# A change to a kernel

A Trainium2 kernel in Tile. Each change is traced through the code before it is run; then its result is given, and at the end why.

## The inputs

From the reference program:

~~~python
D_MODEL = 1024
BATCH = 1
SEQ = 512
DEPTH = 2
N_A_LAYERS = DEPTH // 2
N_B_LAYERS = DEPTH - N_A_LAYERS
HEAD_DIM = 64
MIX_WIDTH = D_MODEL
MEM_HEADS = 4
MEM_WIDTH = MEM_HEADS * HEAD_DIM
MAIN_WIDTH = MIX_WIDTH - MEM_WIDTH
CHUNK = 128
A_GROUPS = 6
A_GROUP_DIM = MAIN_WIDTH // A_GROUPS
FOX_HEADS = MAIN_WIDTH // HEAD_DIM
Q_BLOCK = 128
N_MEM = 256
D_FF = -(-8 * D_MODEL // (3 * 256)) * 256
RMS_EPS = 1e-6
LN_EPS = 1e-5
FORGET_BIAS = 4.0
kernel_name = "yoco_gmlp_fox_memory_hybrid"
_drawn_inputs = setup_inputs
def setup_inputs(seed: int = 0) -> dict:
    key = jax.random.key(seed)
    ks = jax.random.split(key, 24)
    f32 = jnp.float32
    def dense(k, shape, fan_in):
        return jax.random.normal(k, shape, f32) * (fan_in ** -0.5)
    def gain(k, shape):
        return 1.0 + 0.05 * jax.random.normal(k, shape, f32)
    x = jax.random.normal(ks[0], (BATCH, SEQ, D_MODEL), f32)
    mem = jax.random.normal(ks[1], (BATCH, N_MEM, D_MODEL), f32)
    w_shared_kv = jnp.concatenate([
        dense(ks[19], (D_MODEL, 2 * MAIN_WIDTH), D_MODEL),
        0.1 * dense(ks[20], (D_MODEL, FOX_HEADS), D_MODEL)], axis=-1)
    return {
        'x': x,
        'mem': mem,
        'ln_mix_pre': gain(ks[2], (DEPTH, D_MODEL)),
        'ln_mix_post': gain(ks[3], (DEPTH, D_MODEL)),
        'ln_ffn_pre': gain(ks[4], (DEPTH, D_MODEL)),
        'ln_ffn_post': gain(ks[5], (DEPTH, D_MODEL)),
        'ln_mem': gain(ks[6], (DEPTH, D_MODEL)),
        'w_mem_kv': dense(ks[7], (DEPTH, D_MODEL, 2 * MEM_WIDTH), D_MODEL),
        'w_out': dense(ks[8], (DEPTH, MIX_WIDTH, D_MODEL), MIX_WIDTH),
        'w_ffn_gate': dense(ks[9], (DEPTH, D_MODEL, D_FF), D_MODEL),
        'w_ffn_up': dense(ks[10], (DEPTH, D_MODEL, D_FF), D_MODEL),
        'w_ffn_down': dense(ks[11], (DEPTH, D_FF, D_MODEL), D_FF),
        'w_in_a': dense(ks[12], (N_A_LAYERS, D_MODEL, 2 * MAIN_WIDTH + MEM_WIDTH), D_MODEL),
        'w_spatial': dense(ks[13], (N_A_LAYERS, A_GROUPS, CHUNK, CHUNK), CHUNK),
        'b_spatial': 1.0 + 0.05 * jax.random.normal(ks[14], (N_A_LAYERS, A_GROUPS, CHUNK), f32),
        'ln_v_g': gain(ks[15], (N_A_LAYERS, MAIN_WIDTH)),
        'ln_v_b': 0.02 * jax.random.normal(ks[16], (N_A_LAYERS, MAIN_WIDTH), f32),
        'ln_shared': gain(ks[17], (D_MODEL,)),
        'w_shared_kv': w_shared_kv,
        'b_forget': FORGET_BIAS + 0.1 * jax.random.normal(ks[18], (FOX_HEADS,), f32),
        'w_in_b': dense(ks[21], (N_B_LAYERS, D_MODEL, MAIN_WIDTH + MEM_WIDTH), D_MODEL),
    }
def setup_inputs(seed=0):
    import zlib
    import numpy as np
    out = dict(_drawn_inputs(seed))
    spreads = {}
    factors = {'ln_mem': 5.18,
     'ln_v_b': 5.969,
     'b_forget': 28.472,
     'b_spatial': 2.788,
     'ln_v_g': 4.021,
     'ln_shared': 8.0}
    for name, (base, spread) in spreads.items():
        noise = np.random.default_rng([zlib.crc32(name.encode()), seed]).standard_normal(out[name].shape)
        drawn = base * np.exp(spread * noise) if base else spread * noise
        out[name] = jnp.asarray(drawn.astype(out[name].dtype))
    for name, factor in factors.items():
        out[name] = (out[name] * factor).astype(out[name].dtype)
    return out
~~~

## The kernel

This version passes the check below. Parts that the changes do not touch are left out, as marked.

~~~python
from contextlib import ExitStack, contextmanager
from itertools import cycle
import concourse.bass as bass
import concourse.tile as tile
from concourse import mybir
from concourse._compat import with_exitstack
F32 = mybir.dt.float32
F32R = mybir.dt.float32r
BF16 = mybir.dt.bfloat16
AF = mybir.ActivationFunctionType
ALU = mybir.AluOpType
AX = mybir.AxisListType
PSUM = bass.MemoryType.PSUM
P = 128
T = 512
D = 1024
KT = 8
TB = T // P
NMEM = 256
# ... lines 20 to 27 left out
WIDE = 256 + HEADS
# ... lines 29 to 33 left out
def hybrid(ctx: ExitStack, tc: tile.TileContext, i: dict, out: bass.AP):
# ... lines 35 to 38 left out
    tp = ctx.enter_context(tc.tile_pool(name="temps", bufs=4))
    wp = ctx.enter_context(tc.tile_pool(name="weights", bufs=4))
    sp = ctx.enter_context(tc.tile_pool(name="small", bufs=8))
    pp = ctx.enter_context(tc.tile_pool(name="psum", bufs=3, space=PSUM))
    hp = ctx.enter_context(tc.tile_pool(name="rows", bufs=1))
    dp = ctx.enter_context(tc.tile_pool(name="scratch", bufs=1, space=bass.MemoryType.DRAM))
    n_of = {}
    last_load, last_exp, last_split, last_hi, last_turn = ([None] for _ in range(5))
    def name(s):
        n_of[s] = n_of.get(s, 0) + 1
        return f"{s}_{n_of[s]}"
    def act(s, dt=F32R, shape=(P, T)):
        return ap.tile(list(shape), dt, tag="a", name=name(s))
# ... lines 52 to 65 left out
    for _ in range(9):
# ... lines 67 to 96 left out
    def pair_of_parts(n=512, aside=False):
        if aside:
            return act("whi"), act("wlo")
        return tuple(wp.tile([P, 2 * WIDE], F32R, tag=t, name=name("w" + t), bufs=8)[:, :n] for t in ("hi", "lo"))
    def cut(pair, w):
        return [(pair[0][:, d : d + w], pair[1][:, d : d + w]) for d in range(0, pair[0].shape[1], w)]
    def raw_tile():
        return wp.tile([P, 1024], F32, tag="raw", name=name("raw"), bufs=4)
    def loaded(src, raw=None):
        raw = raw_tile() if raw is None else raw
        load(raw, src)
        return raw
    def prepared(src, shape, eng=None):
        raw = wp.tile([P, 1024], F32, tag="raw", name=name("raw"), bufs=4)
        n = shape[0] * shape[1]
        dst = raw[:, :n].rearrange("p (a b) -> p a b", a=src.shape[1]) if len(src.shape) == 3 else raw[:, :n]
        load(dst, src)
        return weight_parts(raw, shape, eng)
    def weight_parts(raw, shape, eng=None):
        n = shape[0] * shape[1]
        parts = []
        for d in range(0, n, 512):
            pair = pair_of_parts(min(512, n - d))
            split(raw[:, d : min(d + 512, n)], *pair, eng)
            parts += cut(pair, shape[1])
        return parts
    two_sums, to_sum, credit, last_pow, last_scale = {}, [], [0, 0], [], []
    def load(dst, src):
        last_load[0] = nc.sync.dma_start(dst, src)
        credit[1] += credit[0]
        if credit[1] >= 1:
            credit[1] -= 1
            sums_ahead()
    def sums_ahead():
        if not to_sum:
            return
        w, layer, m = to_sum.pop(0)
        both = two_sums[w, layer, m] = dp.tile([P, 1040], F32, tag=name("sums"), name=name("sums"))[:, :1024]
        with behind(last_load[0]):
            if w == "w_out":
                four = both.rearrange("p (m k c) -> p m k c", m=4, k=2)
                c = slice(256 * m, 256 * m + 128)
                for dh in range(2):
                    nc.sync.dma_start(four[:, :, dh, :],
                                      i[w][layer, 4 * dh : 4 * dh + 4, :, c].rearrange("m p c -> p m c"))
                more = i[w][layer, 4:8, :, 256 * m : 256 * m + 256].rearrange("m p c -> p m c")
                G.dma_start(both.rearrange("p (m c) -> p m c", m=4), more, accum_op=ALU.add)
            elif w == "w_down":
                four = both.rearrange("p (m k c) -> p m k c", m=4, k=2)
                for dh in range(2):
                    nc.sync.dma_start(four[:, :, dh, :],
                                      i[w][layer, 4 * dh : 4 * dh + 4, :, m, :].rearrange("m p c -> p m c"))
                more = i[w][layer, 4:8, :, m : m + 2, :].rearrange("m p k c -> p m (k c)")
                with behind(*(last_pow if m == 2 else ())):
                    G.dma_start(both.rearrange("p (m c) -> p m c", m=4), more, accum_op=ALU.add)
            else:
# ... lines 153 to 171 stand in the diff
    def token_products(o, x, w, tb, start, stop):
        c = slice(tb * P, (tb + 1) * P)
        mm3(o.rearrange("p (m c) -> p m c", c=P), (x[0][:, c], x[1][:, c]), w, start, stop)
    def mm3(o, w, x, start, stop, more=False):
        PE.matmul(o, w[0], x[0], start=start, stop=False, skip_group_check=more)
        PE.matmul(o, w[0], x[1], start=False, stop=False, skip_group_check=more)
        return PE.matmul(o, w[1], x[0], start=False, stop=stop, skip_group_check=more)
    def group(ws, xs, cols, tags, nk=KT, what="ps", after={}, lag=0):
        c0, c1 = cols
        outs = [ps(t, (P, c1 - c0), s=what) for t in tags]
        def step(b, k):
            return mm3(outs[b], ws[b][k], (xs[k][0][:, c0:c1], xs[k][1][:, c0:c1]), k == 0, k == nk - 1)
        last = len(ws) - 1
        for k in range(nk):
            for b in range(last):
                end = step(b, k)
            for x in range(0 if k == lag else k, k + 1) if k >= lag else ():
                end = step(last, x)
            if k in after:
                with behind(end):
                    after[k]()
        return outs
    def queue(blocks):
        fs, loads = [], {}
        for load, some in blocks:
            loads.setdefault(max(len(fs) - 3, 0), []).append(load)
            fs += some
        def run(n):
            for f in (*loads.get(n, ()), fs[n]):
                f()
        return [lambda n=n: run(n) for n in range(len(fs))]
    def take(pieces, n):
        some = pieces[:n]
        del pieces[:n]
        return some
    @contextmanager
    def behind(*some):
        with ExitStack() as stack:
            for x in some:
                stack.enter_context(tc.issue_after(x.ins))
            yield
    def later(src_dst):
        with tc.issue_after(last_load[0].ins):
            for dst, src in src_dst:
                nc.sync.dma_start(dst, src)
    def split(src, hi, lo, eng=None):
        last_hi[0] = A.copy(hi, src)
        last_split[0] = last_hi[0], (eng or V).tensor_sub(lo, src, hi)
    def scaled_parts(src, g, hi, lo):
        last_hi[0] = A.activation(hi, src, AF.Copy, scale=g)
        return V.scalar_tensor_tensor(out=lo, in0=src, scalar=g, in1=hi, op0=ALU.mult, op1=ALU.subtract)
# ... lines 223 to 227 left out
    class Norm:
# ... lines 229 to 239 left out
        def finish(self, cols):
# ... lines 241 to 244 left out
            for tb in tbs:
                some = self.sums(tb, cols)
# ... lines 247 to 251 left out
        def sums(self, tb, cols):
# ... lines 253 to 260 left out
    class PairNorm(Norm):
# ... lines 262 to 273 left out
        def sums(self, tb, cols):
# ... lines 275 to 279 left out
    def normed_parts(block, k, cols, hi, lo):
        c0, c1 = cols
        return scaled_parts(h[:, k, c0:c1], gain(block, k), hi[:, c0:c1], lo[:, c0:c1])
    def parts(s):
        return [(act(f"{s}hi"), act(f"{s}lo")) for _ in range(KT)]
# ... lines 285 to 287 left out
    def load_mem():
        tiles = [plain("mem", (P, 2, NMEM)) for _ in range(KT // 2)]
        for k2, t in enumerate(tiles):
            nc.sync.dma_start(t, i["mem"][:, 2 * k2 : 2 * k2 + 2, :])
        return tiles
# ... lines 293 to 307 left out
    def mem_inputs(layer, memt):
        xs = []
        for k in range(KT):
            t = act("mparts", shape=(P, 2, NMEM))
            scaled_parts(memt[k // 2][:, k % 2, :], gain(G_MEM + layer, k), t[:, 0, :], t[:, 1, :])
            xs.append((t[:, 0, :], t[:, 1, :]))
        return xs
    def mem_project(layer, xs, wk):
        keys = []
        wv = [prepared(i["w_mem_v"][layer, kh], (4, 256)) for kh in range(2)]
        for m in range(2):
# ... lines 319 to 321 left out
            for j in range(2):
                own, other = rows(j)
                both = act("memk", shape=(P, 2, NMEM))
                A.copy(both[own, 0, :], kf[own, :])
                V.tensor_sub(both[own, 1, :], kf[own, :], both[own, 0, :])
                if layer:
                    G.dma_start(both[other, :, :].bitcast(F32), both[own, :, :].bitcast(F32))
                else:
                    A.copy(both[other, 0, :], kf[own, :])
                    V.tensor_sub(both[other, 1, :], kf[own, :], both[own, 0, :])
                keys.append(both)
        vals = []
        for mt in range(2):
# ... lines 335 to 341 left out
            vals.append(act("memv", shape=(P, MH, 2, 64)))
            split(vf.rearrange("p (a b) -> p a b", a=MH), vals[mt][:, :, 0, :], vals[mt][:, :, 1, :])
        return keys, vals
    def store(src, mixed, m):
        mixed[m] = act("mixedhi"), act("mixedlo")
        split(src, *mixed[m])
    joined = {}
    def join(o, mixed, m, j, whole=None):
        own, _ = rows(j)
# ... lines 351 to 357 left out
        if j:
            return (lambda: whole(m, joined[m])) if whole else lambda: split(joined[m], *mixed[m])
    class Softmax:
# ... lines 361 to 374 left out
        def turn(self, n, pieces):
            tr = ps("tr", s="tr")
            hi, lo = temp("pT", dt=F32R), temp("pT", dt=F32R)
# ... lines 378 to 380 left out
            split(tr[:, :w], hi[:, :w], lo[:, :w])
            last_turn[0] = last_hi[0]
            self.tr[n] = hi, lo
# ... lines 384 to 408 left out
    class FoxHead(Softmax):
# ... lines 410 to 414 left out
        def logits(self, tb):
            qa, qc, ka, kc = self.parts
# ... lines 417 to 447 left out
    def attend(heads, before={}, between={}):
# ... lines 449 to 451 left out
        for n, u in enumerate(list(heads) + [None]):
# ... lines 453 to 456 left out
            for what in steps:
# ... lines 458 to 463 left out
                elif what[0] in "SN":
                    if u:
                        (u.logits if what[0] == "S" else u.norm)(x)
                elif r and x in r.blocks:
                    rest = (r.transpose if what[0] == "T" else r.values)(x)
                    if rest:
                        late.append(rest)
# ... lines 471 to 474 left out
    def mem_heads(layer, q, mixed, whole=None):
        heads = [MemHead(layer, pr, j, q, mixed, whole) for pr in range(2) for j in range(2)]
        return heads
    def layer_a():
        a = parts("a")
        pre = Norm()
        wq, w0 = ([], []), []
        raws = [wp.tile([P, 1024], F32, tag="raw", name=name("raw"), bufs=4) for _ in range(4)]
        def some_weights(raw, src, half, parts, w):
            c = slice(512 * half, 512 * half + 512)
            last_load[0] = nc.sync.dma_start(raw[:, c], src[:, c])
            pair = pair_of_parts()
            split(raw[:, c], *pair)
            parts.extend(cut(pair, w))
        def first_rows():
            pair = pair_of_parts()
            w = raws[2][:, :512]
# ... lines 492 to 496 left out
            for k in range(2):
                hi, lo = (t[:, 256 * k : 256 * k + 256] for t in pair)
                with behind(*ends):
                    V.tensor_copy(hi, w[:, 256 * k : 256 * k + 256])
                    V.tensor_sub(lo, w[:, 256 * k : 256 * k + 256], hi)
                ends = [normed_parts(G_MIX_PRE, k, cols, *a[k]) for cols in ((FULL,) if k else HALVES)]
            w0.extend(cut(pair, 256))
        def query_weights(m, half):
            some_weights(raws[m], i["w_a_q"][m], half, wq[m], P)
        def first_value_weights(n):
            some_weights(raws[2 + n // 2], i["w_a_v"][0, n // 2], n % 2, w0, 256)
# ... lines 508 to 549 left out
        def value_block(j):
            w, o = [], []
            def load():
                for kh in range(2):
                    w.extend(prepared(i["w_a_v"][j, kh], (4, 256)))
            def piece(tk, kh):
                if kh == 0:
                    o.append(ps("mm", (P, 256), s="v"))
# ... lines 558 to 564 left out
            return load, [lambda tk=tk, kh=kh: piece(tk, kh) for tk in range(TB) for kh in range(2)]
        with tc.tile_pool(name="sgu", bufs=1) as lp:
# ... lines 567 to 584 left out
            qf = [plain("q") for _ in range(2)]
# ... lines 586 to 594 left out
            q = [(act("q"), act("q")) for _ in range(2)]
            for f, pair in zip(qf, q):
                stacked(f, FULL, pair)
            mem_kv.append(mem_project(0, xs, wk))
# ... lines 599 to 604 left out
            wsf = wp.tile([P, 1024], F32, tag="raw", name="wsf", bufs=4)
# ... lines 606 to 610 left out
            def spatial_parts():
                for g in range(0, NG, 2):
                    both = wp.tile([P, 2 * WIDE], F32R, tag="hi" if g else "lo", name=name("whi"), bufs=8)[:, :512] \
                        .rearrange("p (a b c) -> p a b c", a=2, b=2)
                    split(wsf[:, g * P : (g + 2) * P].rearrange("p (a c) -> p a c", a=2), both[:, :, 0, :], both[:, :, 1, :])
                    two_ws.append(both)
                    ws.extend(both[:, n] for n in range(2))
            def spatial_bias():
# ... lines 619 to 621 left out
                for n, both in enumerate(two_ws):
                    o = ps("lg", (P, 2, P), s="rows")
                    for part in range(2):
                        PE.matmul(o, tri[:, 384:], both[:, :, part, :], start=part == 0, stop=part == 1)
# ... lines 626 to 635 left out
            def gate_weights(n):
                while len(wu) < min(n, NG):
                    wu.append(prepared(i["w_a_u"][len(wu)], (KT, P)))
            def gate_piece(k):
                if k == 0:
                    gate_weights(1)
                    gate.append(ps("mm"))
                mm3(gate[0], wu[0][k], a[k], k == 0, k == KT - 1)
            def gate_inputs(m):
                gate_weights(m + 2)
                [o] = group([wu[m]], a, FULL, ["lg"]) if m else gate
                us.append(plain("u"))
# ... lines 648 to 650 left out
            to_sum.extend(("w_out", 0, q) for q in range(2))
            pairs = OutPairs(0)
            between[1].append(sums_ahead)
            between[2].append(sums_ahead)
            between[1].append(spatial_parts)
            between[3].append(spatial_bias)
            between[4] = [lambda k=k: gate_piece(k) for k in range(KT)]
            attend(mem_heads(0, q, mixed, pairs.whole), between=between)
# ... lines 659 to 670 left out
            def normed(j):
                for tp2 in range(2):
                    vt = vg[j, tp2]
                    for n in range(2):
                        tk = 2 * tp2 + n
                        if n:
                            A.activation(vt[:, n, :], vt[:, n, :], AF.Identity, bias=nb[:, tk : tk + 1],
                                         scale=rv[:, tk : tk + 1])
                        else:
                            V.tensor_scalar(out=vt[:, n, :], in0=vt[:, n, :], scalar1=mv[:, tk, 0:1],
                                            scalar2=rv[:, tk : tk + 1], op0=ALU.subtract, op1=ALU.mult)
                    hi, lo = act("vhi", shape=(P, 2, 256)), act("vlo", shape=(P, 2, 256))
                    split(vt, hi, lo)
                    vp[j, tp2] = (hi, lo)
            def spatial(g):
                t = temp("s", (P, TB, P))
                c = slice((g % 2) * P, (g % 2 + 1) * P)
                for tp2 in range(2):
                    o = ps("mm", (P, 2, 2, P), s="s")
                    hi, lo = vp[g // 2, tp2]
                    for n in range(2):
                        PE.matmul(o[:, n], hi[:, n, c], ws[g], start=True, stop=False)
                        PE.matmul(o[:, n, 1, :], lo[:, n, c], ws[g][:, 0, :], start=False, stop=True)
                    two = t[:, 2 * tp2 : 2 * tp2 + 2, :]
                    V.scalar_tensor_tensor(out=two, in0=o[:, :, 0, :], scalar=vcols[:, g : g + 1],
                                           in1=bsp[:, g, :].unsqueeze(1).to_broadcast([P, 2, P]),
                                           op0=ALU.mult, op1=ALU.add)
                    V.scalar_tensor_tensor(out=two, in0=o[:, :, 1, :], scalar=vcols[:, g : g + 1], in1=two,
                                           op0=ALU.mult, op1=ALU.add)
                t2 = temp("sgu")
                V.tensor_mul(t2, t.rearrange("p a b -> p (a b)"), us[g])
                if g < 2:
                    pairs.whole(g, t2)
                else:
                    store(t2, mixed, g)
            to_sum.extend(("w_gate", 0, 6 + 2 * j) for j in range(8))
            credit[0] = 0.5
            gate_inputs(0)
            stats()
            gate_inputs(1)
            normed(0)
            gate_inputs(2)
            normed(1)
            normed(2)
# ... lines 715 to 722 stand in the diff
            for g in range(3, NG):
                spatial(g)
                for f in take(more, 5 if g < NG - 1 else 4):
                    f()
        return mix_tail(0, mixed, pairs.ys)
    def tail_of(xs, load, ys, eps=None, last=False, turned_sign=False):
        ws, tail_split = {}, [None]
        nk = len(xs)
        ss, v, r = small("ss", 12), small("v"), small("r")
        def tail(tb, halfway=None, ahead=None):
            if not ws:
                for dh in range(2):
                    for kp in range(nk // 2):
                        ws[kp, dh] = load(kp, dh, dh == 1)
                tail_split[0] = last_split[0]
            c = slice(tb, tb + 1)
            final = last and tb == TB - 1
            two = small("two", 1) if final else None
            with_gain = [temp("yg") for _ in range(2)] if final else None
            at = [(0, 0, 4), (1, 0, 2), (1, 2, 4)] if final else [(0, 0, 4), (1, 0, 4)]
            for n, (dh, m0, m1) in enumerate(at):
                o = ps("lg" if dh and m0 == 0 else "mm", s="y")
                cols = slice(m0 * P, m1 * P)
                for k in range(nk):
                    w = [part[:, m0:m1, :] for part in ws[k // 2, dh][k % 2]]
                    token_products(o[:, cols], xs[k], w, tb, k == 0, k == nk - 1)
                y = ys[tb][dh][:, cols]
                (V.tensor_sub if turned_sign and dh else V.tensor_add)(y, o[:, cols], y)
                junk = temp("sq", (P, T), "sq", 3, BF16)
                one = ss[:, 3 * tb + n : 3 * tb + n + 1]
                if final and n == len(at) - 1:
                    V.tensor_tensor_reduce(out=junk[:, cols], in0=y, in1=y, scale=1.0 / D, scalar=two,
                                           op0=ALU.mult, op1=ALU.add, accum_out=v[:, c])
                    rows = ps("lg", s="rows")
                    for k in range(4):
                        PE.transpose(rows[:, k * P : (k + 1) * P], h[:, k, tb * P : (tb + 1) * P], ident)
                    o = ps("mm", s="idle")
                    for x in range(8):
                        PE.transpose(o[:, x % 4 * P : (x % 4 + 1) * P], ident, ident)
# ... lines 762 to 768 left out
                elif n == len(at) - 1:
# ... lines 770 to 783 left out
                return
            first = ahead() if ahead else ()
            def scale():
                with behind(*first):
                    for y in ys[tb]:
                        A.activation(y, y, AF.Copy, scale=r[:, c])
            if ahead:
                return scale
            scale()
        return tail, ys, tail_split
    def turned(ys, k, tbs, out):
        for n, tb in enumerate(tbs):
            PE.transpose(out[:, n * P : (n + 1) * P], ys[tb][k // 4][:, k % 4 * P : (k % 4 + 1) * P], ident)
    def residual(o, k, cols, post):
        c0, c1 = cols
        V.scalar_tensor_tensor(out=h[:, k, c0:c1], in0=o, scalar=gain(post, k), in1=h[:, k, c0:c1],
                               op0=ALU.mult, op1=ALU.add)
    def out_part(layer, mixed):
        ys = [[None] * 2 for _ in range(TB)]
        def block(dh):
            w, o = [], []
            def load():
                for kp in range(2):
                    w.extend(out_weights(layer, kp, dh))
            def piece(tb, n):
                if n == 0:
                    o.append(ps("mm", s="y"))
                for k in range(2 * n, 2 * n + 2):
                    token_products(o[tb], mixed[ORDER[k]], w[k], tb, k == 0, k == 3)
                if n == 1:
                    ys[tb][dh] = plain("y")
                    A.copy(ys[tb][dh], o[tb])
            return load, [lambda tb=tb, n=n: piece(tb, n) for tb in range(TB) for n in range(2)]
        return ys, [block(dh) for dh in range(2)]
    class OutPairs:
        ORDERED = (0, 2, 3, 1, 6, 5, 4)
        def __init__(self, layer):
            self.layer, self.waiting, self.pairs = layer, {}, []
            self.ys = [[None] * 2 for _ in range(TB)]
# ... lines 823 to 830 stand in the diff
            flat = lambda x: x.rearrange("p a b -> p (a b)")
            t = temp("tsum")
            one = act("mixedhi"), act("mixedlo")
            split(u1, *one)
            V.tensor_sub(t[:, left], u1[:, right], u0[:, right])
            V.tensor_sub(u0[:, right], u0[:, left], u0[:, right])
            V.scalar_tensor_tensor(out=t[:, right], in0=u0[:, right], scalar=-1.0, in1=u1[:, right],
                                   op0=ALU.mult, op1=ALU.subtract)
            zero = act("mixedhi"), act("mixedlo")
            split(u0, *zero)
            V.scalar_tensor_tensor(out=u1[:, left], in0=t[:, right], scalar=-1.0, in1=u1[:, left],
                                   op0=ALU.mult, op1=ALU.subtract)
            both, last = (flat(p()), flat(p())), p()
            split(t, *both)
            split(u1[:, left], last[:, 0], last[:, 1])
            half = lambda pair, c: tuple(x[:, c] for x in pair)
            self.pairs.append({0: half(zero, left), 6: half(zero, right), 2: half(one, left), 5: half(one, right),
                               1: half(both, left), 3: half(both, right), 4: (last[:, 0], last[:, 1])})
# ... lines 849 to 869 stand in the diff
                V.tensor_add(r["a11"], r["a21"], r["a11"])
            elif n == 5:
                V.tensor_add(r["a12"], r["a11"], r["a12"])
            src = r[{0: "a11", 1: "s3", 2: "a12", 3: "a11", 4: "a22", 5: "a12", 6: "a21"}[n]]
            w = pair_of_parts()
            split(src, *(x.rearrange("p (m c) -> p m c", c=P) for x in w))
            return w
        def product(self, n, q, w):
            bank = {0: "x", 3: "x", 6: "x", 5: "x", 2: "z", 1: "y", 4: "y"}[n]
            first = n in (0, 2, 1)
            if first and q == 0:
                self.o[bank] = [ps("tr" if bank == "x" else "lg", s="y") for _ in range(2)]
            for t in range(2):
                x = self.pairs[q][n]
                tokens = slice(t * P, (t + 1) * P)
                mm3(self.o[bank][t], tuple(part[:, tokens] for part in x), w, first and q == 0, False, True)
                if q:
                    self.tap(n, t, self.o[bank][t])
        def tap(self, n, t, o):
            ys = self.ys
            if n in (0, 3, 6):
                kept = self.o[n, t] = act("kept", F32)
                A.copy(kept, o)
            if n == 5:
                ys[2 + t][0] = plain("y")
                A.copy(ys[2 + t][0], o)
            elif n in (2, 4, 6):
                tb, dh = {2: (t, 0), 4: (t, 1), 6: (2 + t, 1)}[n]
                ys[tb][dh] = plain("y")
                V.tensor_add(ys[tb][dh], self.o["y"][t] if n == 6 else o, self.o[{2: 0, 4: 3, 6: 6}[n], t])
        def pieces(self):
            order = [(n, q) for n in self.ORDERED for q in range(2)]
            ready = {}
            def begin():
                for x in range(3):
                    ready[x] = self.weights(*order[x])
            def run(x):
                if x + 3 < len(order):
                    ready[x + 3] = self.weights(*order[x + 3])
                self.product(*order[x], ready.pop(x))
            return begin, [lambda x=x: run(x) for x in range(len(order))]
    def mix_tail(layer, mixed, ys):
# ... lines 912 to 918 stand in the diff
        h0, h1 = HALVES
        xs = {} if scaled is not None else parts("xs")
        def turn(half, pairs):
            cols = HALVES[half]
            c0, c1 = cols
            for j in pairs:
                tr = ps("tr", s="yt")
                for x in range(2):
                    turned(ys, 2 * j + x, (2 * half, 2 * half + 1), tr[:, 256 * x : 256 * x + 256])
                for x in range(2):
                    residual(tr[:, 256 * x : 256 * x + 256], 2 * j + x, cols, post)
                    if scaled is None:
                        normed_parts(pre, 2 * j + x, cols, *xs[2 * j + x])
                if scaled is not None:
                    scaled[j, half] = plain("hs", (P, 2, 256))
                    awaited = half == 0 and j == 3
                    if awaited:
                        xs[j, half] = [act(f"xs{n}", shape=(P, 2, 256)) for n in ("hi", "lo")]
                        for x in range(2):
                            scaled_parts(h[:, 2 * j + x, c0:c1], gain(pre, 2 * j + x),
                                         *(t[:, x, :] for t in xs[j, half]))
                    for x in range(2):
                        to, of, by = scaled[j, half][:, x, :], h[:, 2 * j + x, c0:c1], gain(pre, 2 * j + x)
                        if awaited:
                            V.tensor_scalar_mul(to, of, by)
                        else:
                            A.activation(to, of, AF.Copy, scale=by)
                    if not awaited:
                        xs[j, half] = pair_parts("xs", scaled[j, half])
                nnorm.pair(j, cols)
            return last_hi
        def inputs(half):
            if scaled is not None:
                return [tuple(t[:, k % 2, :] for t in xs[k // 2, half]) for k in range(KT)]
            c0, c1 = HALVES[half]
            return [tuple(t[:, c0:c1] for t in xs[k]) for k in range(KT)]
        for tb in range(3):
            tail(tb)
        turn(0, range(2))
# ... lines 958 to 974 left out
    def pair_parts(s, src, room=None):
        hi, lo = room or [act(f"{s}{n}", shape=(P, 2, 256)) for n in ("hi", "lo")]
        split(src, hi, lo)
        return hi, lo
    def combined(xs, scaled, xp):
        t3, d2, t4 = [], [], []
        for j in range(2):
# ... lines 982 to 984 left out
            t3.append(pair_parts("t3", b12))
            V.scalar_tensor_tensor(out=b22, in0=b11, scalar=-1.0, in1=b22, op0=ALU.mult, op1=ALU.subtract)
            d2.append(pair_parts("d2", b22))
            V.scalar_tensor_tensor(out=b21, in0=b22, scalar=-1.0, in1=b21, op0=ALU.mult, op1=ALU.subtract)
            t4.append(pair_parts("t4", b21, [xp.tile([P, 2, 256], F32R, tag="t4", name=name("t4")) for _ in range(2)]))
        def end():
            for j in range(2):
                split(scaled[j, 0], *xs[j, 1])
        halves = lambda pairs: [tuple(t[:, x, :] for t in p) for p in pairs for x in range(2)]
        quadrant = lambda j, half: halves([xs[j, half], xs[j + 1, half]])
        return (quadrant(0, 0), halves(t3), quadrant(2, 0), halves(d2), halves(t4), quadrant(2, 1), quadrant(0, 1)), end
    class Seven:
        def __init__(self, xs, w, layer, m, tag, rows, room=None, raws=None):
            raws = raws or raw_tile
            self.xs, self.tag, self.rows, self.room = xs, tag, rows, room
            self.parts = {}
            if (w, layer, m) in two_sums:
                both, raw = loaded(two_sums[w, layer, m], raws()), loaded(i[w][layer, m], raws())
                self.s3, self.a21 = both[:, :512], both[:, 512:]
                self.a22 = temp("a22")
                nc.sync.dma_start(self.a22, i[w][layer, m + 1, :, 512:])
                self.summed = True
            else:
                raw, more = loaded(i[w][layer, m], raws()), loaded(i[w][layer, m + 1], raws())
                self.a21, self.a22 = more[:, :512], more[:, 512:]
                self.summed = False
            self.a11, self.a12 = raw[:, :512], raw[:, 512:]
        def form(self, n):
            a11, a12, a21, a22 = self.a11, self.a12, self.a21, self.a22
            if n == 7:
                if not self.summed:
                    self.s3 = temp("s3")
                    with behind(last_split[0][1]):
                        V.tensor_add(self.s3, a11, a21)
                        V.tensor_add(a21, a21, a22)
                return self.s3
            if n == 6:
                V.tensor_add(a11, a21, a11)
            elif n == 3:
                V.tensor_add(a12, a11, a12)
            return {1: a11, 2: a12, 3: a12, 4: a22, 5: a21, 6: a11}[n]
        def product(self, o, x, n, more=False):
            pair = pair_of_parts()
            split(self.form(n), *pair)
            for k, w in enumerate(cut(pair, P)):
                mm3(o, w, self.xs[x][k], k == 0 and not more, k == KT // 2 - 1, more)
        def run(self, n):
# ... lines 1032 to 1038 left out
            elif n == 7:
# ... lines 1040 to 1042 left out
            elif n == 6:
                self.product(self.p, 3, 6, True)
                A.copy(self.s2[:, left], self.p)
            elif n == 4:
                self.product(self.q[:, left], 4, 4, True)
            elif n == 2:
                self.product(self.x, 2, 2, True)
                A.copy(self.s1[:, left], self.x)
            elif n == 5:
# ... lines 1052 to 1059 left out
    class Down:
        def __init__(self, layer, k, u0, u1, t):
            self.layer, self.k, self.u0, self.u1, self.t = layer, k, u0, u1, t
            self.parts = {}
        def form(self, n):
            left, right = (slice(*c) for c in HALVES)
            u, c = {0: (self.u0, left), 1: (self.t, left), 2: (self.u1, left), 3: (self.t, right),
                    4: (self.u1, left), 5: (self.u1, right), 6: (self.u0, right)}[n]
            tag, bufs = ("acc", 2) if n == 2 else ("p", 6)
            both = self.parts[n] = tp.tile([P, 2, 256], F32R, tag=tag, name=name("ff"), bufs=bufs)
            split(u[:, c], both[:, 0], both[:, 1])
        def sums(self):
# ... lines 1072 to 1083 left out
        def weights(self, which, raws=None):
            raws = raws or raw_tile
            four = lambda t: t.rearrange("p (m c) -> p m c", m=4)
            sums = four(two_sums["w_down", self.layer, self.k]) if which else None
            if which == 0:
                self.a12 = four(temp("a12"))
                nc.sync.dma_start(self.a12, self.block(0, 1))
            elif which == 1:
                raw, t = four(raws()), four(temp("t"))
                src = i["w_down"][self.layer, :4, :, self.k : self.k + 2, :].rearrange("m p k c -> p m (k c)")
                last_load[0] = nc.sync.dma_start(raw, src)
                last_load[0] = nc.sync.dma_start(t, sums[:, :, P:])
                self.a11, self.a12, self.a21 = raw[:, :, :P], raw[:, :, P:], t
            else:
                raw = raws()
                self.s3, self.a22 = four(raw[:, :512]), four(raw[:, 512:])
                last_load[0] = nc.sync.dma_start(self.s3, sums[:, :, :P])
                last_load[0] = nc.sync.dma_start(self.a22, self.block(1, 1))
        def product(self, n, o, start, stop):
            if n == 3:
                V.tensor_add(self.a11, self.a21, self.a11)
            elif n == 5:
                V.tensor_add(self.a12, self.a11, self.a12)
            src = {0: "a11", 1: "s3", 2: "a12", 3: "a11", 4: "a22", 5: "a12", 6: "a21"}[n]
            if n not in self.parts:
                self.form(n)
            both = self.parts.pop(n)
            w = pair_of_parts()
            split(getattr(self, src), *(x.rearrange("p (m c) -> p m c", c=P) for x in w))
            for t in range(2):
                tokens = slice(t * P, (t + 1) * P)
                mm3(o[t], (both[:, 0, tokens], both[:, 1, tokens]), w, start, stop, True)
    def feed_forward(layer, phase, xp, meanwhile=None):
# ... lines 1117 to 1120 left out
        def hidden(gate, up, f, cols):
# ... lines 1122 to 1129 left out
            split(ff[:, :n], f[0][:, c0:c1], f[1][:, c0:c1])
        fs = [(act("fhi"), act("flo")) for _ in range(2)]
# ... lines 1132 to 1143 left out
        kept_h = dp.tile([P, KT, T], F32, tag=name("rows"), name=name("rows"))
# ... lines 1145 to 1149 left out
        ys = [[None] * 2 for _ in range(TB)]
        kept_y = dp.tile([TB, 2, P, T], F32, tag=name("plain"), name=name("plain"))
        kept = [ps("tr", s="x") for _ in range(2)]
        for tb, dh in [(t, d) for d in range(2) for t in range(2)] + [(t, d) for t in (2, 3) for d in range(2)]:
# ... lines 1154 to 1165 left out
        def places():
            j = len(downs)
            downs.append(Down(layer, 2 + 2 * j, act("u", F32), plain("u"),
# ... lines 1169 to 1174 left out
        def up_rows(row, u, some):
            if row:
                V.scalar_tensor_tensor(out=u, in0=u, scalar=-1.0, in1=gates[1], op0=ALU.mult, op1=ALU.mult)
                if not some:
                    downs[-1].form(2)
            else:
                V.tensor_mul(u, u, gates[0])
            if some:
                split(u, *some[row])
            elif not row:
                downs[-1].sums()
        def sets(m, some=None):
            sums_ahead()
            yield Seven(xs, "w_gate", layer, m, "mm", gate_rows, raws=more_raws if m == 4 else None)
# ... lines 1189 to 1196 left out
        before = lambda: None
# ... lines 1198 to 1219 left out
        o = {0: [ps("mm", s="p") for _ in range(2)], 3: [ps("lg", s="p") for _ in range(2)]}
        one, two, aside = [], [], []
        def tap(n):
            for t in range(2):
                x, y = o[n][t], ys[t]
                z = ys[2 + t]
                if n == 0:
                    one.append(act("ua", F32))
                    A.copy(one[t], x)
                    y[0] = act("ya", F32)
                    V.tensor_add(y[0], x, aside[t])
                elif n == 3:
                    V.tensor_add(one[t], x, one[t])
                elif n == 6:
                    two.append(act("ub", F32))
                    V.tensor_add(two[t], x, one[t])
                elif n == 5:
                    z[0] = act("yb", F32)
                    V.tensor_add(z[0], x, two[t])
                elif n == 1:
# ... lines 1240 to 1258 left out
        for t in range(2):
            aside.append(temp("aside", tag="acc", bufs=2))
            A.copy(aside[t], kept[t])
        first_pass(1, (5,))
        o[6] = [ps("tr", s="p") for _ in range(2)]
# ... lines 1264 to 1267 left out
        o.update({1: [ps("mm", s="q") for _ in range(2)], 4: [ps("lg", s="q") for _ in range(2)]})
# ... lines 1269 to 1285 left out
        fs = [(act("fhi"), act("flo")) for _ in range(4)]
        before = None
# ... lines 1288 to 1308 left out
        return tail_of(fs, lambda kp, dh, aside: down_weights(layer, 18 + 2 * kp, dh, aside), ys, eps, layer == 1, True)
    def layer_b(phase, fp):
        bnorm = PairNorm()
        r4b = bnorm.r4
        qm = [(act("q"), act("q")) for _ in range(2)]
        qs = [plain("q") for _ in range(6)]
# ... lines 1315 to 1330 left out
        def shared_inputs(k0, k1):
            for k in range(k0, k1):
                s_act.append((act("shi"), act("slo")))
                normed_parts(G_SHARED, k, FULL, *s_act[k])
        def pair_block(src, xs, use):
            w, o = [], []
            def load():
                w.extend(prepared(src, (KT, P)))
            def piece(n):
                if n == 0:
                    o.append(ps("mm", s="qk"))
# ... lines 1342 to 1345 left out
            return load, [lambda n=n: piece(n) for n in range(4)]
        def query_block(m):
            return pair_block(i["w_b_q"][m], a, lambda o: queries(m, o, FULL))
        def key_block(m):
            def use(o):
                keys.append(act("k", F32))
# ... lines 1352 to 1358 left out
        def wide_weights(kh):
            raw = loaded(i["w_v"][0, kh])
            if kh == 0:
                later([(wf, i["w_f"]), (bf, i["b_f"].partition_broadcast(P))])
            parts = []
            for x in range(2):
                hi, lo = (t.rearrange("p (a b) -> p a b", a=2) for t in pair_of_parts(2 * WIDE))
                split(raw[:, 512 * x : 512 * x + 512].rearrange("p (a b) -> p a b", a=2),
                      hi[:, :, :256], lo[:, :, :256])
                k = 4 * kh + 2 * x
                split(wf[:, k : k + 2, :], hi[:, :, 256:], lo[:, :, 256:])
                parts += [(hi[:, n, :], lo[:, n, :]) for n in range(2)]
            return parts
        def value_block(j):
            w, o = [], []
            n = WIDE if j == 0 else 256
            def load():
                for kh in range(2):
                    w.extend(prepared(i["w_v"][j, kh], (4, 256)) if j else wide_weights(kh))
            def piece(tk, kh):
                if kh == 0:
                    o.append(ps("mm", (P, n), s="v"))
# ... lines 1381 to 1390 left out
            return load, [lambda tk=tk, kh=kh: piece(tk, kh) for tk in range(TB) for kh in range(2)]
# ... lines 1392 to 1395 left out
        def logarithms():
# ... lines 1397 to 1407 left out
            gates["parts"] = fsmall("lfh", F32R), fsmall("lfl", F32R)
            split(lf, *gates["parts"])
# ... lines 1410 to 1419 left out
        qcs, kcs = [[act(s) for _ in range(2)] for s in ("qc", "kc")]
# ... lines 1421 to 1423 left out
        def pair_split(pr):
            pair["q"], pair["k"] = pair_of_parts(), pair_of_parts()
            split(qs[pr], *pair["q"])
            split(keys[pr], *pair["k"])
        def head_sums(u, n):
            _, qc, _, kc = u.parts
            G.dma_start(qc[66:68, :].bitcast(F32), cc[n : n + 33 : 32, :].bitcast(F32))
            G.dma_start(kc[64:66, :].bitcast(F32), cc[64 + n : 64 + n + 33 : 32, :].bitcast(F32))
        def head_parts(u, n):
            own, other = rows(u.j)
            qc, kc = qcs[n % 2], kcs[n % 2]
            u.parts = qa, qc, ka, kc = act("qa"), qc, act("ka"), kc
# ... lines 1436 to 1441 left out
        heads, before = [], {}
        for n in range(HEADS):
            pr, j = divmod(n, 2)
            u = FoxHead(pr, j, split_vals[pr % 2], mixed)
            def values(u=u):
                for t2 in range(2):
                    src = vals[u.pr // 2, t2][:, :, (u.pr % 2) * P : (u.pr % 2 + 1) * P]
                    dst = u.vals[:, 2 * t2 : 2 * t2 + 2]
                    split(src.rearrange("p a (b c) -> p a b c", b=2), dst[:, :, :, 0, :], dst[:, :, :, 1, :])
            make = lambda u=u, n=n: head_parts(u, n)
            before[n - 1] = [make] if j else [lambda pr=pr: pair_split(pr), make, values]
            heads.append(u)
# ... lines 1454 to 1458 left out
        for tb in range(TB):
            n = T - tb * P
            for x, part in enumerate(gates["parts"]):
# ... lines 1462 to 1482 left out
    def memory():
        xs = mem_inputs(1, load_mem())
        yield
        mem_kv.append(mem_project(1, xs, mem_key_weights(1)))
        yield
    gain_rows = []
    def end_gains():
# ... lines 1490 to 1493 left out
        for dh in range(2):
            gain_rows.append(plain("gr"))
            nc.sync.dma_start(gain_rows[dh], row[4 * dh : 4 * dh + 4, :].rearrange("m c -> (m c)").partition_broadcast(P))
        yield
    with tc.tile_pool(name="ffn0", bufs=4) as xp:
# ... lines 1499 to 1501 left out
    with tc.tile_pool(name="ffn1", bufs=4) as xp:
        tail, ys, _ = feed_forward(1, phase, xp, end_gains())
# ... lines 1504 to 1528 left out
    for tb in range(TB):
        parts = iter((range(4), range(4, 8)))
        done = lambda: give(tb - 1, next(parts))
        tail(tb, done if tb == TB - 1 else None)
        for some in parts if tb else ():
# ... lines 1534 to 1541 left out
def kernel(**inputs):
# ... lines 1543 to 1553 left out
    arrays = {
# ... lines 1555 to 1562 left out
        "w_out": stack(lambda w: flat(_blocks(w)[:, :, ORDER]), x["w_out"]),
# ... lines 1564 to 1586 left out
~~~

## The check

Each version is built for the chip and then run in the instruction-level simulator with its race detector on. The run must end, and the outputs must be finite and agree with the reference within bounds. A version can fail by a data race, a semaphore race, a deadlock, NaN or inf, wrong values, a read of memory that it has not written, or a refusal by the build. The simulator fills memory that was never written with NaN and refuses most reads of bytes that still belong to an earlier tile. Tile gives a tile its slot at its first write; tiles of one tag take their slots in the order in which the code first writes them, while other ready work may be reordered; a deadlock over slots is found when the kernel is built.

## Change 1, to the kernel above

~~~diff
--- before.py
+++ after.py
@@ -153,19 +153,28 @@
                 nc.sync.dma_start(both.rearrange("p (a c) -> p a c", a=2),
                                   i[w][layer, m : m + 2, :, :512].rearrange("a p c -> p a c"))
                 G.dma_start(both, i[w][layer, m + 1], accum_op=ALU.add)
-    def moving_pair(src, aside=False):
+    def moving_pair(src, aside=False, apart=False):
+        parts = []
+        if apart:
+            raws = [act("raw", F32).rearrange("p (m c) -> p m c", m=4) for _ in range(2)]
+            for x in range(2):
+                load(raws[x], src[:, :, x * P : x * P + P])
+            for raw in raws:
+                hi, lo = (t.rearrange("p (m c) -> p m c", m=4) for t in pair_of_parts(aside=aside))
+                split(raw, hi, lo)
+                parts.append((hi, lo))
+            return parts
         raw = wp.tile([P, 1024], F32, tag="raw", name=name("raw"), bufs=4)
         load(raw.rearrange("p (m c) -> p m c", m=4), src)
         four = raw.rearrange("p (m k c) -> p m k c", m=4, k=2)
-        parts = []
         for x in range(2):
             hi, lo = (t.rearrange("p (m c) -> p m c", m=4) for t in pair_of_parts(aside=aside))
             split(four[:, :, x, :], hi, lo)
             parts.append((hi, lo))
         return parts
-    def out_weights(layer, kp, dh, aside=False):
+    def out_weights(layer, kp, dh, aside=False, apart=False):
         return moving_pair(i["w_out"][layer, 4 * dh : 4 * dh + 4, :, 256 * kp : 256 * kp + 256]
-                           .rearrange("m p c -> p m c"), aside)
+                           .rearrange("m p c -> p m c"), aside, apart)
     def down_weights(layer, k, dh, aside=False):
         return moving_pair(i["w_down"][layer, 4 * dh : 4 * dh + 4, :, k : k + 2, :]
                            .rearrange("m p k c -> p m (k c)"), aside)
@@ -715,8 +724,10 @@
             for m in range(3, NG):
                 if m == 4:
                     pairs.load_first()
+                    pairs.forms(6)
                 spatial(m - 3)
                 gate_inputs(m)
+            pairs.forms(0)
             pairs.load_more()
             begin, more = pairs.pieces()
             begin()
@@ -823,8 +834,8 @@
             self.raws, self.o = {}, {}
         def whole(self, m, f):
             self.waiting[m] = f
-            if m % 2:
-                self.form(self.waiting[m - 1], f)
+        def forms(self, m):
+            self.form(self.waiting[m], self.waiting[m + 1])
         def form(self, u0, u1):
             left, right = (slice(*c) for c in HALVES)
             p = lambda: tp.tile([P, 2, 256], F32R, tag="p", name=name("ff"), bufs=6)
@@ -849,21 +860,17 @@
         def load_first(self):
             four = lambda t: t.rearrange("p (m c) -> p m c", m=4)
             for q in range(2):
-                raw = raw_tile()
+                raw, both = raw_tile(), raw_tile()
                 load(four(raw), i["w_out"][self.layer, :4, :, 256 * q : 256 * q + 256].rearrange("m p c -> p m c"))
-                self.raws[q] = {"a11": four(raw)[:, :, :P], "a12": four(raw)[:, :, P:]}
+                load(both, two_sums["w_out", self.layer, q])
+                self.raws[q] = {"a11": four(raw)[:, :, :P], "a12": four(raw)[:, :, P:],
+                                "s3": four(both)[:, :, :P], "a21": four(both)[:, :, P:]}
         def load_more(self):
-            four = lambda t: t.rearrange("p (m c) -> p m c", m=4)
-            tiles = {}
-            for x in ("a21", "s3", "a22"):
-                for q in range(2):
-                    tiles[x, q] = four(act(x, F32))
-                    sums = four(two_sums["w_out", self.layer, q])
-                    src = {"s3": sums[:, :, :P], "a21": sums[:, :, P:],
-                           "a22": i["w_out"][self.layer, 4:8, :, 256 * q + P : 256 * q + 256]
-                           .rearrange("m p c -> p m c")}[x]
-                    last_load[0] = nc.sync.dma_start(tiles[x, q], src)
-                    self.raws[q][x] = tiles[x, q]
+            for q in range(2):
+                self.raws[q]["a22"] = act("a22", F32).rearrange("p (m c) -> p m c", m=4)
+                last_load[0] = nc.sync.dma_start(
+                    self.raws[q]["a22"],
+                    i["w_out"][self.layer, 4:8, :, 256 * q + P : 256 * q + 256].rearrange("m p c -> p m c"))
         def weights(self, n, q):
             r = self.raws[q]
             if n == 3:
@@ -912,7 +919,7 @@
         attended = last_exp[0]
         def load(kp, dh, aside):
             with behind(attended):
-                return out_weights(layer, 2 + kp, dh, aside)
+                return out_weights(layer, 2 + kp, dh, aside, layer == 0)
         return tail_of([mixed[k] for k in ORDER[4:]], load, ys, turned_sign=layer == 0)
     def boundary(phase, post, pre, nnorm, dst, block, evac, scaled=None):
         tail, ys, tail_split = phase
~~~

### Trace

1. Hunks in order.
 - `moving_pair` gains `apart`. With it set, two `act("raw", F32)` tiles (tag "a", 128x512) replace one `wp` tile of tag "raw", with one load and one `split` each.
 - `out_weights` passes `apart` on.
 - In `layer_a`, `pairs.forms(6)` follows `load_first()` at m == 4, and `pairs.forms(0)` comes before `load_more()`.
 - `whole` only records its tile. `forms(m)` calls `form` on entries m and m+1.
 - `load_first` takes two `raw_tile()` per q, so four in all. The second, `both`, receives `two_sums["w_out", layer, q]`.
 - `load_more` keeps only "a22", in two `act` tiles instead of six.
 - `mix_tail` asks for `apart` when `layer == 0`.

2. `apart` shapes. `act` gives 512 columns, rearranged to (4, 128). `src[:, :, x * P : x * P + P]` is (128, 4, 128) of a source with 256 columns, for x = 0 and 1. `pair_of_parts(aside=...)` gives 512 columns, viewed as (4, 128). `split` then does an A.copy and a V.tensor_sub on equal shapes in SBUF. The old code's `four[:, :, x, :]` picked the same columns x*128 to x*128+127 of each m. The values match, and both tiles are loaded before they are read.

3. Which entries does `waiting` hold when `forms` runs? `forms(6)` reads entries 6 and 7, and `forms(0)` reads 0 and 1. For `g < 2`, `spatial` calls `pairs.whole(g, t2)`: g = 0 at m = 3, g = 1 at m = 4, both before `forms(0)`. The memory heads get `pairs.whole`, called from `join` as `whole(m, joined[m])` inside `attend`, which ends before this loop. The key numbering on that side is in lines left out; the two pairs of memory heads correspond to the last two of eight blocks. `self.pairs` is appended memory first, then 0/1, which is also the order in which the old odd-m trigger ran.

4. Does delaying `forms(0)` exhaust the "p" tag? Each `form` takes three `p()` tiles and the tag has 6 bufs. Two calls make six, as before. The tiles `t2` of g = 0 and 1 now live through `spatial(2)` at m = 5, so three `sgu` temps are alive together. The helper `temp` is left out; its pool default is `bufs=4`, and three fit under that default.

5. Are the sums under the right names? `both` is 128x1024, viewed as (4, 256). `[:, :, :P]` is s3 and `[:, :, P:]` is a21, the same slices of `sums` that `load_more` took. `sums_ahead` runs on `between[1]` and `between[2]` after `to_sum.extend(("w_out", 0, q) ...)`; the old code already used those two entries at `load_more`, and here they are read at m = 4, still after `attend`. The key exists, and the DRAM tile dependency is tracked by Tile. `weights` writes in place to a11 and a12, which are separate halves of `raw`. This closes on content.

6. Now slots of tag "raw". `raw_tile` is `wp.tile([P, 1024], F32, tag="raw", ..., bufs=4)`, and `prepared` uses the same pool, tag and `bufs=4`. How many are needed while the four of `load_first` are alive? First NG: the inputs give A_GROUPS = 6, and the two loops `spatial(m - 3)` for m in 3..NG-1 and `spatial(g)` for g in 3..NG-1 cover each group once only if NG = 6.

7. `gate_weights` by hand, with `while len(wu) < min(n, NG)` and `gate_weights(m + 2)`:
 - `gate_piece(0)`: n = 1, makes wu[0].
 - `gate_inputs(0)`: n = 2, wu[1].
 - `gate_inputs(1)`: n = 3, wu[2].
 - `gate_inputs(2)`: n = 4, wu[3].
 - `gate_inputs(3)`, at loop trip m = 3: n = 5, wu[4].
 - Trip m = 4: `load_first()` runs first and writes raw/both for q = 0 and raw/both for q = 1, four tiles of tag "raw". Then come `forms(6)`, `spatial(1)` and `gate_inputs(4)`: n = 6, so wu[5] is made by `prepared`, a fifth "raw" tile.
 - Trip m = 5: n = 7, capped at 6, so nothing new.

8. When can one of those four be freed? A tile's release depends on all its accessors.
 - `raw` of q holds a11 and a12, read by `weights` for n = 0, 2, 3, 5.
 - `both` of q holds s3 and a21, read for n = 1, 3, 6 (and a21 in the a11 sum).
 - All these reads are in `weights`, first called by `begin()` and then by `run`, both after the m loop. With the order 0, 2, 3, 1, 6, 5, 4, none of the four is finished with before n = 6 is prepared.

 So wu[5]'s DMA has no slot until `weights` has gone most of the way.

9. Can `weights` go ahead of wu[5], since other ready work may be reordered? `weights` does `w = pair_of_parts()` and `split` into tags "hi" and "lo" with 8 bufs. wu[5] goes through `weight_parts`, which also takes two pairs from `pair_of_parts` (1024 columns in two cuts of 512). In code order wu[5]'s "hi" and "lo" tiles are written before those of `begin()`. Tiles of one tag are first written in code order, so the copy into `begin()`'s first "hi" must follow wu[5]'s copy, which reads the raw tile that has no slot.

 The cycle: wu[5] raw load → release of a `load_first` raw → `weights` splits → "hi"/"lo" turn after wu[5] → wu[5] raw load.

10. Is there a second lock or an escape? `group([wu[5]], a, FULL, ["lg"])` at m = 5 takes a PSUM "lg" tile before `product` takes its "lg" tiles for y and z, so that order also puts the later products behind wu[5]. The old `load_first` held only two of four "raw" slots, and wu[5] used one of the other two. An escape would need wu[5] to be made before m = 4 by an unseen line; the printed calls give no such place, and `gate_inputs` itself asks for m + 2.

11. `mix_tail` with `apart` avoids "raw" in the tail, but that comes after the m loop and cannot free a slot for wu[5]. The six "a" slots of `load_more` shrink to two, while `apart` adds some later; the "a" pool's size is left out, and this ranks behind the finding.

12. Weighing: contents, shapes and the order of pairs hold in the printed lines. Step 9 gives a slot cycle that no schedule can avoid under first-write order in a tag, and it is found while the kernel is being built, before any value is computed. The forecast is a deadlock over the four "raw" slots at `gate_inputs(4)`.

Verdict before the run: it deadlocks (chance of passing: 5 in 100).

### Result

The version deadlocked.

~~~text
DeadlockException: Deadlock detected!
Tile room_1_2613 (needed by I-2875, InstDMACopy from kernel.py::125) is waiting for a slot of tag 'h' of pool 'rows' (bufs=1); all of that tag's slots are held by h_1_118.
Tile raw_22_1479 (needed by I-1480, InstDMACopy from kernel.py::125) is waiting for a slot of tag 'raw' of pool 'weights' (bufs=4); all of that tag's slots are held by raw_18_1428, raw_19_1429, raw_20_1435, raw_21_1436.
If the tiles on a line above must be live at the same time, raise bufs= for their tag or give some of them another tag.
  line 1589, in kernel: with tile.TileContext(nc) as tc:
~~~

## Trying a fix

Steps 7 to 9 found it: `raw_18_1428`, `raw_19_1429`, `raw_20_1435` and `raw_21_1436` are the four tiles of `load_first`, and `raw_22_1479`, written by I-1480, is `wu[5]`'s; the wait of `room_1_2613` (I-2875) on `h_1_118` is downstream. The repair must write `wu[5]`'s raw tile before `load_first`.

~~~diff
--- before.py
+++ after.py
@@ -724,4 +724,5 @@
             for m in range(3, NG):
                 if m == 4:
+                    gate_weights(NG)
                     pairs.load_first()
                     pairs.forms(6)
~~~

With `gate_weights(NG)` first, `wu[5]`'s raw tile needs only its own split before its slot frees, and `gate_inputs(4)` makes no fifth. In "hi", two spatial tiles, two of `wu[4]` and two of `wu[5]` make six of 8; "lo" holds five. `forms(6)` stays at m == 4, so temporaries live no longer. The risk left is a hidden shortage: the "a" pool's size is left out, and `apart` draws raw tiles from it in the tail. Chance of passing: 77 in 100.

The patched version passed the check.

The pass confirms that writing `wu[5]` before the four tiles removes the deadlock; the patched version was not run on a chip. The patch cures the fault for the check and keeps the whole change, but puts `wu[5]`'s load ahead of those of `load_first`. "The repair must write" is too strong: fewer "raw" slots held by `load_first`, as before the change, could also break the cycle. That `room_1_2613` is "downstream" was a guess over left-out lines, which the pass bears out.

## Why change 1 failed

The rule that decides the case is the check's own: tiles of one tag are first written in the order in which the code writes them. The "hi" and "lo" tiles of `wu[5]` come before those of `begin()` in the code, so the splits that would free a "raw" slot for `wu[5]` cannot overtake it there.

Before the change, `load_first` took one raw tile per q. Two of the four slots stayed free, and `wu[5]` could use one of them.

On a chip. The build stops while the instructions are being ordered, so no program exists and nothing reaches a chip.

The trace in hindsight. Steps 7 to 9 decided it, and they hold. The count of six groups in step 6 rests on the loop ranges and `A_GROUPS = 6`, since the line that sets NG is left out. Step 3's numbering of the memory heads and step 4's temp slots rest on left-out lines too. The patched version keeps `apart`, the two "a22" tiles and both `forms` calls where the change put them. Its pass therefore settles step 11's doubt about the "a" pool and step 4's three "sgu" temps for this order.

To carry over. When a change makes an early load hold more slots of a shared tag, list every tile of that tag written later in the code before the holders' last reads. Then check whether those reads must wait for such a tile, for instance because they write tiles of another tag in which that tile's readers have the earlier turn.
